# Two-stage transformer stack with modulated mixing, attention, recurrences and gated feed-forward

A Trainium2 kernel in raw Bass, and a series of changes to it. Each change is traced through the code, then its result is given.

The SP queue streams weight panels into the two slots of `raw`; ScalarE copies each into a high part `WH`, VectorE subtracts to get `WL`, and TensorE multiplies them with similarly split activations into PSUM banks. Each of the four `Engine` objects has a done semaphore, and for a counted instruction `Engine.do` returns a `Ticket` with the count that it reaches. A `Carry` holds the tickets of a buffer's or bank's last users, and `take` turns them into waits that stay in `pending` until `flush`. `Book.repeat` runs a loop body once dry to count increments, then emits it under `Fori`, where `take` refers back to the previous pass's ticket. SBUF tensors live in nested `ExitStack` scopes, so later stages reuse bytes, and `everyone()` supplies the tickets that separate the stages.

## The inputs

The reference program's inputs, by name, type and shape:

~~~text
x: float32 [1, 512, 1024]
c: float32 [1, 1024]
ctx: float32 [1, 256, 1024]
c_ctx: float32 [1024]
w_ada: float32 [2, 1024, 6144]
b_ada: float32 [2, 6144]
w_in: float32 [2, 1024, 2304]
w_four: float32 [2, 256, 256]
q_norm: float32 [2, 64]
k_norm: float32 [2, 64]
hg_lb_logits: float32 [2, 2, 256]
hg_norm: float32 [2, 64]
w_out: float32 [2, 1024, 1024]
w_gate: float32 [2, 1024, 2816]
w_up: float32 [2, 1024, 2816]
w_down: float32 [2, 2816, 1024]
final_norm: float32 [1024]
ffn1_w_gate_2: float32 [2, 1024, 2816]
ffn1_w_up_2: float32 [2, 1024, 2816]
ffn1_w_down_2: float32 [2, 2816, 1024]
ffn2_w_gate_2: float32 [2, 1024, 2816]
ffn2_w_up_2: float32 [2, 1024, 2816]
ffn2_w_down_2: float32 [2, 2816, 1024]
norm_pre_2: float32 [2, 3, 1024]
norm_post_2: float32 [2, 3, 1024]
ab_w_in_2: float32 [1, 1024, 2560]
ab_w_out_2: float32 [1, 1024, 1024]
lru_conv_w_2: float32 [1, 4, 512]
lru_conv_b_2: float32 [1, 512]
lru_gate_a_w_2: float32 [1, 8, 64, 64]
lru_gate_a_b_2: float32 [1, 8, 64]
lru_gate_x_w_2: float32 [1, 8, 64, 64]
lru_gate_x_b_2: float32 [1, 8, 64]
lru_lambda_2: float32 [1, 512]
c_w_in_2: float32 [1, 1024, 3072]
c_conv_w_2: float32 [1, 3, 1024]
c_w_out_2: float32 [1, 1024, 1024]
~~~

## The kernel

This version passes the check below. Parts that the changes do not touch are left out, as marked.

~~~python
from contextlib import ExitStack
import numpy as np
import concourse.bass as bass
from concourse import mybir
F32 = mybir.dt.float32
F32R = mybir.dt.float32r
U32 = mybir.dt.uint32
ALU = mybir.AluOpType
ACT = mybir.ActivationFunctionType
AX_X = mybir.AxisListType.X
P = 128
D = 1024
NC = D // P
SEQ, CTX = 512, 256
TOK = SEQ + CTX
BANK = 512
DEPTH = 2
HD = 64
DFF = 2816
GROUPS = [8, 8, 6]
PANEL = NC * 2 * P
EPS = 1e-6
MOD = 6 * NC
SH_A, SC_A, G_A, SH_F, SC_F, G_F = (NC * j for j in range(6))
UF, UQ, UK, UV, UFF, UFB, UI, UHQ, UG, UN = 0, 2, 6, 7, 8, 10, 12, 14, 16, 18
LEVELS = 7
SCALE = HD ** -0.5
NEG = -1e30
# ... lines 29 to 38 left out
COL, NCOL = column_map()
class Ticket:
    def __init__(self, sem, c, k=0, i=None):
        self.sem, self.c, self.k, self.i = sem, c, k, i
    def value(self):
        return self.i * self.k + self.c if self.k else self.c
    def at(self, step):
        return Ticket(self.sem, self.c + self.k * step)
# ... lines 47 to 51 left out
    def set(self, *t):
        self.t, self.stamp = list(t), self.book.loop
    def add(self, *t):
        if self.stamp is not self.book.loop:
            self.t = []
        self.t, self.stamp = self.t + list(t), self.book.loop
class Book:
    def __init__(self, nc):
        self.nc, self.engines, self.carries, self.loop, self.dry = nc, [], [], None, False
    def repeat(self, steps, body):
        if steps == 1:
            body(0)
            return
        before = [(c, list(c.t), c.stamp) for c in self.carries]
        base = {e: e.n for e in self.engines}
        known = {e: dict(e.known) for e in self.engines}
        self.loop, self.dry = {"guards": [], "final": {}, "per": {}, "i": None}, True
        loop = self.loop
        body(0)
        per = {e.sem: e.n - base[e] for e in self.engines}
        final = {c: list(c.t) for c in self.carries if c.stamp is loop}
        for c, t, stamp in before:
            c.t, c.stamp = t, stamp
        for e in self.engines:
            e.n, e.known = base[e], known[e]
        self.loop, self.dry = None, False
        for engine, carry in loop["guards"]:
            if carry in final:
                engine.wait(*carry.t)
        for e in self.engines:
            e.flush()
        with self.nc.Fori(0, steps) as i:
            loop.update(per=per, final=final, i=i)
            self.loop = loop
            body(i)
            for e in self.engines:
                e.flush()
        self.loop = None
        for c in self.carries:
            if c.stamp is loop:
                c.t, c.stamp = [t.at(steps - 1) for t in c.t], None
        for e in self.engines:
            assert e.n == base[e] + per[e.sem]
            e.n = base[e] + steps * per[e.sem]
            e.near = {}
class Engine:
    def __init__(self, book, engine, sem):
        self.book, self.e, self.sem, self.n, self.known, self.near = book, engine, sem, 0, {}, {}
        self.pending = []
        book.engines.append(self)
    def do(self, op, *args, inc=True, sem=None, **kw):
        if not self.book.dry:
            self.flush(op.__name__ in ("activation", "copy_predicated"))
            ins = op(*args, **kw)
            if sem is not None:
                ins.then_inc(sem, 1)
            elif inc:
                ins.then_inc(self.sem, 1)
        if sem is not None or not inc:
            return None
        self.n += 1
        loop = self.book.loop
        if loop is None:
            return Ticket(self.sem, self.n)
        return Ticket(self.sem, self.n, loop["per"].get(self.sem, 0), loop["i"])
    def wait(self, *tickets):
        if self.book.dry:
            return
        for t in tickets:
            if t is None:
                continue
            seen = self.near.get(t.sem) if t.k else self.known.get(t.sem)
            if t.k and (seen is None or seen[0] is not self.book.loop or seen[1] < t.c) or \
                    not t.k and (seen is None or seen < t.c):
                self.pending.append(t)
                if t.k:
                    self.near[t.sem] = (self.book.loop, t.c)
                else:
                    self.known[t.sem] = t.c
    def flush(self, fence=False):
        for t in self.pending:
            self.e.wait_ge(t.sem, t.value())
        if fence and any(t.k for t in self.pending):
            self.e.nop(nofuse=True)
        self.pending = []
    def take(self, carry):
        loop = self.book.loop
        if loop is None or carry.stamp is loop:
            self.wait(*carry.t)
        elif self.book.dry:
            loop["guards"].append((self, carry))
        elif carry in loop["final"]:
            self.wait(*[Ticket(t.sem, t.c - loop["per"][t.sem], loop["per"][t.sem], loop["i"])
                        if t.sem in loop["per"] else t for t in loop["final"][carry]])
        else:
            self.wait(*carry.t)
def ds(start, n):
    return slice(start, start + n) if isinstance(start, int) else bass.ds(start, n)
def program(nc, xT, cvec, cols, panels, ada_panels, w_four, lru_gates, mats, rope1, rope2, dft_x, dft_c, masks,
            causal, out, dbg=None, stop=None):
    n_panels = panels.shape[0] if stop is None else \
        dict(mix0=14, ffn0=48, mix1=62, ffn1=96, b00=130, b01=144, b02=178, b10=212, b11=228)[stop]
    stack = ExitStack()
    with stack:
        def sb(name, shape, dt=F32, scope=stack):
            return scope.enter_context(nc.sbuf_tensor(name, shape, dt))
        def semaphore(name):
            return stack.enter_context(nc.semaphore(name))
        book = Book(nc)
        T = Engine(book, nc.tensor, semaphore("tensor_done"))
        A = Engine(book, nc.scalar, semaphore("scalar_done"))
        V = Engine(book, nc.vector, semaphore("vector_done"))
        G = Engine(book, nc.gpsimd, semaphore("gpsimd_done"))
        SP = nc.sync
        te, ac, ve, gp = nc.tensor, nc.scalar, nc.vector, nc.gpsimd
        raw_in = [semaphore(f"panel_landed_{s}") for s in range(2)]
        high_done, low_done = semaphore("panel_high"), semaphore("panel_low")
        ada_in = [semaphore(f"ada_landed_{s}") for s in range(2)]
        X = sb("X", [P, NC, TOK])
        raw = sb("raw", [P, 2, PANEL])
        WH = [sb(f"WH{s}", [P, NC, 2 * P], F32R) for s in range(2)]
        WL = [sb(f"WL{s}", [P, NC, 2 * P], F32R) for s in range(2)]
        C = sb("C", [P, NCOL])
        M = sb("M", [P, mats.shape[1], P])
        mod = sb("mod", [P, DEPTH, MOD, 2])
        SQ = [sb(f"SQ{s}", [P, TOK]) for s in range(2)]
        RS = sb("RS", [P, TOK])
        PS = stack.enter_context(nc.psum_tensor("PS", [P, 8, BANK], F32))
        bank = [Carry(book) for _ in range(8)]
        c_SQ, c_RS, c_X, c_XN = [Carry(book), Carry(book)], Carry(book), Carry(book), Carry(book)
        ONES, EYE, BO, RQ, D0, D1, R0, R1, R2, DC, DS = (M[:, j, :] for j in range(11))
        stack.enter_context(nc.Block())
        loads = [0]
        def load(eng, *pairs):
            sem = semaphore(f"load_{loads[0]}")
            loads[0] += 1
            eng.flush()
            for dst, src in pairs:
                eng.e.dma_start(dst, src).then_inc(sem, 16)
            return Ticket(sem, 16 * len(pairs))
        def col(name, j=0, n=1):
            return C[:, ds(COL[name] + j, n)]
        def everyone(*engines):
            return [Ticket(e.sem, e.n) for e in (engines or (T, A, V, G))]
        for s in range(2):
            SP.dma_start(raw[:, s, :], panels[s]).then_inc(raw_in[s], 16)
        with nc.sync.Fori(1, n_panels // 2) as i:
            for s in range(2):
                SP.wait_ge(low_done, i * 2 + (s - 1))
                SP.dma_start(raw[:, s, :], panels[bass.ds(i * 2 + s, 1)].rearrange("a p n -> p (a n)"))\
                    .then_inc(raw_in[s], 16)
        t_const = load(G, (C[:], cols), (M[:], mats))
        t_cv_x = load(A, (X[:, :, :], xT))
        split_n = [0]
        used = [Carry(book), Carry(book)]
        def split(offset=0):
            n = split_n[0] + offset
            loop = book.loop
            k, i = (1, loop["i"]) if loop else (0, None)
            s = n % 2
            A.wait(Ticket(raw_in[s], 16 * (n // 2 + 1), 16 * k, i))
            A.take(used[s])
            A.do(ac.activation, WH[s].rearrange("p k n -> p (k n)"), raw[:, s, :], ACT.Copy, sem=high_done)
            V.wait(Ticket(high_done, n + 1, 2 * k, i))
            V.do(ve.tensor_tensor, WL[s].rearrange("p k n -> p (k n)"), raw[:, s, :],
                 WH[s].bitcast(F32).rearrange("p k n -> p (k n)"), ALU.subtract, sem=low_done)
        def panel(n_local, nk, rhs, ready, ctx, epilogue, p, last):
# ... lines 219 to 224 left out
            XH, XL = rhs
            for j in range(2):
                T.wait(Ticket(low_done, n + 1, k2, i))
                T.take(bank[j])
                if ctx:
# ... lines 230 to 244 left out
                epilogue(p * 2 + j, j, t)
        def gemm(n, nk, rhs, ready, ctx, epilogue, final=False, first=0):
            pairs = n // 2 - (1 if final else 0)
            if pairs == 1:
                for u in range(2):
                    panel(u, nk, rhs, ready, ctx, epilogue, first + u, False)
            elif pairs > 1:
                def body(i):
                    for u in range(2):
                        panel(u, nk, rhs, ready, ctx, epilogue, i * 2 + (first + u), False)
                book.repeat(pairs, body)
            split_n[0] += 2 * pairs
            left = n - 2 * pairs
            for u in range(left):
                panel(0, nk, rhs, ready, ctx, epilogue, first + 2 * pairs + u, final and u == left - 1)
                split_n[0] += 1
        def spans(ctx):
            return [(0, SEQ, 0), (SEQ, TOK, 1)] if ctx else [(0, SEQ, 0)]
        def mean_square(src, n, ctx):
            N = TOK if ctx else SEQ
            T.take(bank[6])
            T.take(bank[7])
            for c in range(n):
                u = c % 2
                A.take(c_SQ[u])
                A.take(c_X)
                t = A.do(ac.activation, SQ[u][:, 0:N], src(c)[:, 0:N], ACT.Square)
                T.wait(t)
                for a, b, q in spans(ctx):
                    t = T.do(te.matmul, PS[:, 6 + q, 0:b - a], ONES, SQ[u][:, a:b], start=c == 0, stop=c == n - 1)
                c_SQ[u].set(t)
            inverse_root(6, N, t)
        def inverse_root(b, N, t):
            V.wait(t)
            V.take(c_RS)
            flat = PS[:, b:b + 2, :].rearrange("p b n -> p (b n)")
            t = V.do(ve.tensor_scalar, RS[:, 0:N], flat[:, 0:N], EPS, None, ALU.add)
            bank[b].set(t)
            bank[b + 1].set(t)
            A.wait(t)
            t = A.do(ac.activation, RS[:, 0:N], RS[:, 0:N], ACT.Sqrt)
            V.wait(t)
            t = V.do(ve.reciprocal, RS[:, 0:N], RS[:, 0:N])
            c_RS.set(t)
            return t
        def normed(XH, XL, ctx, gain, shift, free):
            tickets = []
            V.wait(*free)
            A.wait(*free)
            for c in range(NC):
                u = c % 2
                V.take(c_SQ[u])
                V.take(c_RS)
                V.take(c_X)
                for a, b, q in spans(ctx):
                    t = V.do(ve.scalar_tensor_tensor, SQ[u][:, a:b], X[:, c, a:b], gain(c, q), RS[:, a:b],
                             ALU.mult, ALU.mult)
                A.wait(t)
                for a, b, q in spans(ctx):
                    t = A.do(ac.activation, XH[:, c, a:b], SQ[u][:, a:b], ACT.Identity,
                             bias=shift(c, q) if shift else 0.0)
                V.wait(t)
                for a, b, q in spans(ctx):
                    t = V.do(ve.scalar_tensor_tensor, XL[:, c, a:b], SQ[u][:, a:b], shift(c, q) if shift else 0.0,
                             XH[:, c, a:b].bitcast(F32), ALU.add, ALU.subtract)
                c_SQ[u].set(t)
                tickets.append(t)
            c_RS.add(t)
            c_X.add(t)
            return lambda k: [tickets[k]]
        def split_chunks(XH, XL, src, n, ctx, src_ready, free):
            tickets = []
            N = TOK if ctx else SEQ
            A.wait(*free)
            V.wait(*free)
            A.wait(*src_ready)
            V.wait(*src_ready)
            for c in range(n):
                t = A.do(ac.activation, XH[:, c, 0:N], src(c)[:, 0:N], ACT.Copy)
                V.wait(t)
                tickets.append(V.do(ve.tensor_tensor, XL[:, c, 0:N], src(c)[:, 0:N],
                                    XH[:, c, 0:N].bitcast(F32), ALU.subtract))
            return lambda k: [tickets[k]]
        def modulation(l, cv, t_cv):
            scope = ExitStack()
            ada_raw = sb(f"ada_raw_{l}", [P, 2, NC, 2 * P], F32, scope)
            A.wait(*everyone())
            def body(i):
                for s in range(2):
                    loop = book.loop
                    k, it = (16, loop["i"]) if loop else (0, None)
                    A.take(c_ada[s])
                    if not book.dry:
                        A.flush()
                        ac.dma_start(ada_raw[:, s, :, :].rearrange("p k n -> p (k n)"),
                                     ada_panels[bass.ds(i * 2 + (l * MOD // 2 + s), 1)]
                                     .rearrange("a p n -> p (a n)")).then_inc(ada_in[s], 16)
                    T.wait(Ticket(ada_in[s], 16 * (l * MOD // 4 + 1), k, it))
                    T.wait(t_cv)
                    T.take(bank[4 + s])
                    for j in range(2):
                        for k_ in range(NC):
                            t = T.do(te.matmul, PS[:, 4 + s, j * 2:j * 2 + 2], ada_raw[:, s, k_, j * P:(j + 1) * P],
                                     cv[:, k_, :], start=k_ == 0, stop=k_ == NC - 1, inc=k_ == NC - 1 and j == 1)
                    c_ada[s].set(t)
                    V.wait(t)
                    V.wait(t_const)
                    bias = C[:, ds(i * 4 + (COL["b_ada"] + l * MOD + 2 * s), 2)].unsqueeze(2).broadcast_to([P, 2, 2])
                    t = V.do(ve.tensor_tensor, mod[:, l, ds(i * 4 + 2 * s, 2), :],
                             PS[:, 4 + s, 0:4].rearrange("p (a b) -> p a b", a=2), bias, ALU.add)
                    bank[4 + s].set(t)
            book.repeat(MOD // 4, body)
            t = Ticket(V.sem, V.n)
            V.wait(t)
            for sc in (SC_A, SC_F):
                t = V.do(ve.tensor_scalar, mod[:, l, sc:sc + NC, :], mod[:, l, sc:sc + NC, :], 1.0, None, ALU.add)
            A.wait(t)
            V.wait(t)
            scope.close()
        c_ada = [Carry(book), Carry(book)]
        def ffn(tag, ctx, gain, shift, down, final=False):
            N = TOK if ctx else SEQ
            with ExitStack() as scope:
                XH = sb(f"XH_{tag}", [P, NC, N], F32R, scope)
                XL = sb(f"XL_{tag}", [P, NC, N], F32R, scope)
                HH = sb(f"HH_{tag}", [P, NC, N], F32R, scope)
                HL = sb(f"HL_{tag}", [P, NC, N], F32R, scope)
                GA = [sb(f"GA{s}_{tag}", [P, N], F32, scope) for s in range(1)]
                mean_square(lambda c: X[:, c, :], NC, ctx)
                ready = normed(XH, XL, ctx, gain, shift, everyone())
                c_GA, c_hid = Carry(book), Carry(book)
                for g, nk in enumerate(GROUPS):
                    hid = Carry(book)
                    def gate_up(c, j, t, hid=hid):
                        if j == 0:
                            A.wait(t)
                            A.take(c_GA)
                            for a, b, q in spans(ctx):
                                ta = A.do(ac.activation, GA[0][:, a:b], PS[:, 2 * q, 0:b - a], ACT.Silu)
                                bank[2 * q].set(ta)
                            c_GA.set(ta)
                            return
                        m = c_of(c)
                        V.wait(t)
                        V.take(c_GA)
                        for a, b, q in spans(ctx):
                            tv = V.do(ve.tensor_tensor, GA[0][:, a:b], PS[:, 2 * q + 1, 0:b - a], GA[0][:, a:b],
                                      ALU.mult)
                            bank[2 * q + 1].set(tv)
                        A.wait(tv)
                        ta = A.do(ac.activation, HH[:, ds(m, 1), :], GA[0][:, :].unsqueeze(1), ACT.Copy)
                        V.wait(ta)
                        tv = V.do(ve.tensor_tensor, HL[:, ds(m, 1), :], GA[0][:, :].unsqueeze(1),
                                  HH[:, ds(m, 1), :].bitcast(F32), ALU.subtract)
                        c_GA.set(tv)
                        hid.set(tv)
                    def c_of(c):
                        return half[0]
                    half = [0]
                    panel_epilogue(nk, (XH, XL), ready, ctx, gate_up, half)
                    t_hid = hid.t
                    def ready_h(k, nk=nk, t_hid=t_hid):
                        return t_hid if k == nk - 1 else [Ticket(V.sem, t_hid[0].c - per_chunk(ctx))]
                    gemm(NC // 2, nk, (HH, HL), ready_h, ctx, lambda c, j, t, g=g: down(c, g, j, t),
                         final=final and g == len(GROUPS) - 1)
                return everyone()
        def per_chunk(ctx):
            return 3 if ctx else 2
        def panel_epilogue(nk, rhs, ready, ctx, gate_up, half):
            pairs = nk // 2
            def body(i):
                for u in range(2):
                    half[0] = i * 2 + u
                    panel(u, NC, rhs, ready, ctx, gate_up, 0, False)
            book.repeat(pairs, body)
            split_n[0] += nk
        def add_to_x(l, g_col, ctx):
            def down(c, g, j, t):
                V.wait(t)
                V.take(c_X)
                for a, b, q in spans(ctx):
                    t = V.do(ve.scalar_tensor_tensor, X[:, ds(c, 1), a:b], PS[:, ds(2 * q + j, 1), 0:b - a],
                             mod[:, l, ds(c + g_col, 1), q:q + 1].rearrange("p a b -> p (a b)"),
                             X[:, ds(c, 1), a:b], ALU.mult, ALU.add)
                    bank[2 * q + j].set(t)
                c_X.set(t)
            return down
        def head_norm(dst, src, N, gain, src_t):
            A.wait(*src_t)
            A.take(c_SQ[0])
            t = A.do(ac.activation, SQ[0][:, 0:N], src, ACT.Square)
            T.wait(t)
            T.take(bank[6])
            T.take(bank[7])
            for a in range(0, N, BANK):
                b = min(N, a + BANK)
                t = T.do(te.matmul, PS[:, 6 + a // BANK, 0:b - a], BO, SQ[0][:, a:b], start=True, stop=True)
            c_SQ[0].set(t)
            inverse_root(6, N, t)
            V.take(c_RS)
            t = V.do(ve.scalar_tensor_tensor, dst, src, gain, RS[:, 0:N], ALU.mult, ALU.mult)
            c_RS.add(t)
            return t
        def rope(dst, src, N, tab, direct, rotate, t_src, t_dst):
            cos, sin = tab
            T.wait(*t_src)
            T.take(bank[6])
            T.take(bank[7])
            for a in range(0, N, BANK):
                b = min(N, a + BANK)
                t = T.do(te.matmul, PS[:, 6 + a // BANK, 0:b - a], rotate, src[:, a:b], start=True, stop=True)
            rot = PS[:, 6:8, :].rearrange("p b n -> p (b n)")
            V.wait(t, *t_dst)
            t = V.do(ve.tensor_tensor, dst, rot[:, 0:N], sin[:, 0:N], ALU.mult)
            if direct is not None:
                T.wait(t)
                for a in range(0, N, BANK):
                    b = min(N, a + BANK)
                    td = T.do(te.matmul, PS[:, 6 + a // BANK, 0:b - a], direct, src[:, a:b], start=True, stop=True)
                V.wait(td)
            plain = src if direct is None else rot[:, 0:N]
            V.take(c_SQ[1])
            V.wait(*t_src)
            t2 = V.do(ve.tensor_tensor, SQ[1][:, 0:N], plain, cos[:, 0:N], ALU.mult)
            bank[6].set(t2)
            bank[7].set(t2)
            V.wait(t2)
            t = V.do(ve.tensor_tensor, dst, dst, SQ[1][:, 0:N], ALU.add)
            c_SQ[1].set(t)
            return t
        def attend(scope, tag, dest, n_chunks, prep, tiles, K, Vt, groups, t_kv, t_mask, mask):
            QR = sb(f"QR_{tag}", [P, TOK], F32, scope)
            PB = [sb(f"PB{s}_{tag}", [P, TOK], F32, scope) for s in range(2)]
            PT = [sb(f"PT{s}_{tag}", [P, TOK], F32, scope) for s in range(2)]
            OT = [sb(f"OT{s}_{tag}", [P, P], F32, scope) for s in range(2)]
# ... lines 480 to 485 left out
            for grp in range(groups):
                kv_of = (lambda c: grp) if groups > 1 else (lambda c: c)
                def body(i, grp=grp):
# ... lines 489 to 493 left out
                    def scores(x):
# ... lines 495 to 505 left out
                        S = PS[:, 2 * b:2 * b + 2, :].rearrange("p b n -> p (b n)")[:, 0:nk]
# ... lines 507 to 580 left out
                book.repeat(n_chunks // groups, body)
        def token_major(dst, src, n, t_src, t_dst):
            T.wait(*t_src)
            A.wait(*t_dst)
            for j in range(n):
                b = 4 + j % 2
                T.take(bank[b])
                t = T.do(te.transpose, PS[:, b, 0:P], src(j), EYE)
                A.wait(t)
                t = A.do(ac.activation, dst(j), PS[:, b, 0:P], ACT.Copy)
                bank[b].set(t)
            return t
        def fourier(l, U, ctx, t_in):
            with ExitStack() as scope:
                AB = sb(f"AB_{l}", [P, TOK // P, 2, 2, P], F32, scope)
                WF = sb(f"WF_{l}", [P, 2, 2 * P], F32, scope)
                Z = sb(f"Z_{l}", [P, 2, SEQ], F32, scope)
                FX = sb(f"FX_{l}", [P, 2, SEQ // P, SEQ], F32, scope)
                FC = sb(f"FC_{l}", [P, 2, CTX // P, CTX], F32, scope)
                G.wait(*t_in)
# ... lines 601 to 616 left out
                for a, n, tab in ((0, SEQ, FX), (SEQ, CTX, FC))[:2 if ctx else 1]:
# ... lines 618 to 628 left out
                    for m in range(2):
                        T.take(bank[2 + m])
                        for fc in range(2):
                            t = T.do(te.matmul, PS[:, 2 + m, 0:n], WF[:, fc, m * P:(m + 1) * P], Z[:, fc, 0:n],
                                     start=fc == 0, stop=fc == 1)
                        V.wait(t)
                        tz = V.do(ve.tensor_copy, U[:, UF + m, a:a + n], PS[:, 2 + m, 0:n])
                        bank[2 + m].set(tz)
                    V.wait(t)
            return everyone()
        def attention1(l, U, ctx, t_in):
            with ExitStack() as scope:
                tab = sb(f"rope_{l}", [P, 2, TOK], F32, scope)
                KK = sb(f"KK_{l}", [P, 2, TOK], F32, scope)
                VT = sb(f"VT_{l}", [P, TOK // P, P], F32, scope)
                qn = sb(f"qn_{l}", [P, TOK], F32, scope)
                for e in (T, A, V, G):
                    e.wait(*t_in)
                t_tab = load(G, (tab[:], rope1))
                T.wait(t_tab)
                V.wait(t_tab)
                cs = (tab[:, 0, :], tab[:, 1, :])
                t_k = head_norm(qn[:], U[:, UK, :], TOK, col("k_norm", l), [])
                for kv, (direct, rotate) in enumerate(((D0, R0), (D1, R1))):
                    t_kk = rope(KK[:, kv, :], qn[:, :], TOK, cs, direct, rotate, [t_k], [])
                t_v = token_major(lambda j: VT[:, j, :], lambda j: U[:, UV, j * P:(j + 1) * P], TOK // P, [], [])
                c_qn = Carry(book)
                c_qn.set(t_kk)
                N = TOK if ctx else SEQ
                def prep(QR, c):
                    V.take(c_qn)
                    src = U[:, ds(c + UQ, 1), 0:N].rearrange("p a n -> p (a n)")
                    t = head_norm(qn[:, 0:N], src, N, col("q_norm", l), [])
                    t = rope(QR[:, 0:N], qn[:, 0:N], N, cs, None, RQ, [t], [])
                    c_qn.set(t)
                    return t
                tiles = [(q, 0, TOK, False) for q in range(0, SEQ, P)]
                if ctx:
                    tiles += [(q, SEQ, CTX, False) for q in range(SEQ, TOK, P)]
                attend(scope, f"a{l}", lambda c, q0: U[:, ds(c + UQ, 1), q0:q0 + P], 4, prep, tiles,
                       lambda hp, kv, k0, n: KK[hp, kv, k0:k0 + n],
                       lambda kv, h, kt: VT[:, kt, kv * HD:(kv + 1) * HD], 2, [t_kk, t_v], None, None)
            return everyone()
        def hgrn(l, U, ctx, t_in):
            NT = TOK // P
            with ExitStack() as scope:
                cum = sb(f"cum_{l}", [P, 2, 2, TOK], F32, scope)
                E = [sb(f"E{d}_{l}", [P, LEVELS + 2, 2, P], F32, scope) for d in range(2)]
                VT = sb(f"hVT_{l}", [P, NT, 2 * P], F32, scope)
                VS = [sb(f"VS{d}_{l}", [P, 2 * P], F32, scope) for d in range(2)]
                KT = [sb(f"KT{d}_{l}", [P, 2 * P], F32, scope) for d in range(2)]
                att = [sb(f"att{d}_{l}", [P, 2, 2, P], F32, scope) for d in range(2)]
                MK = sb(f"MK_{l}", [P, 2, LEVELS, P], U32, scope)
                S = [sb(f"S{d}_{l}", [P, 2, P], F32, scope) for d in range(2)]
# ... lines 683 to 685 left out
                O = sb(f"O_{l}", [P, 2, TOK], F32, scope)
# ... lines 687 to 735 left out
                N = TOK if ctx else SEQ
# ... lines 737 to 764 left out
                def halves(ap, h):
                    return ap.rearrange("p f (b t) -> p f b t", t=2 * h)
# ... lines 767 to 866 left out
                                     PS[hp, 4 + d, 2 * P + fc * P + hf * HD:2 * P + fc * P + (hf + 1) * HD],
                                     ALU.mult, ALU.add)
                    c_S[d].set(t)
                    c_el[d].set(t)
                    bank[4 + d].set(t)
                nx, nctx = SEQ // P, CTX // P
                def ctx_body(i):
                    step(0, i + nx, ctx)
                    step(1, i * -1 + (NT - 1), ctx)
                def x_body(i):
                    step(0, i, True)
                    step(1, i * -1 + (nx - 1), True)
                book.repeat(nctx, ctx_body)
                book.repeat(nx, x_body)
                A.wait(*c_O.t)
                for fc in range(2):
                    t_g = A.do(ac.activation, U[:, UG + fc, 0:N], U[:, UG + fc, 0:N], ACT.Silu)
                    t = head_norm(O[:, fc, 0:N], O[:, fc, 0:N], N, col("hg_norm", l), c_O.t)
                    V.wait(t, t_g)
                    V.do(ve.tensor_tensor, U[:, 6 + fc, 0:N], O[:, fc, 0:N], U[:, UG + fc, 0:N], ALU.mult)
            return everyone()
        def checkpoint(name):
            if dbg is not None and name in dbg:
                sem = semaphore("dbg_" + name)
                t = everyone()
                G.wait(*t)
                G.flush()
                gp.dma_start(dbg[name], X[:, :, :]).then_inc(sem, 16)
                for e in (T, A, V, G):
                    e.wait(Ticket(sem, 16))
            return stop == name
        def finish(wait):
            for e in (T, V, G):
                e.flush()
            outs = semaphore("out_landed")
# ... lines 902 to 905 left out
        with ExitStack() as first:
            cv = sb("cv", [P, NC, 2], F32, first)
            t = load(A, (cv[:], cvec))
            A.wait(t)
            t_cv = A.do(ac.activation, cv[:], cv[:], ACT.Silu)
            A.wait(t_cv_x, t_const)
            V.wait(t_cv_x, t_const)
            T.wait(t_const)
            mean_square(lambda c: X[:, c, :], NC, True)
            modulation(0, cv, t_cv)
            split(0)
            for l in range(DEPTH):
                full = l < DEPTH - 1
                if l:
                    modulation(l, cv, t_cv)
                def gain_of(j, l=l):
                    return lambda c, q: mod[:, l, j + c, q:q + 1]
                with ExitStack() as mixing:
                    U = sb(f"U_{l}", [P, UN, TOK], F32, mixing)
                    with ExitStack() as scope:
                        XH = sb(f"XHp_{l}", [P, NC, TOK], F32R, scope)
                        XL = sb(f"XLp_{l}", [P, NC, TOK], F32R, scope)
                        free = everyone()
                        if l:
                            mean_square(lambda c: X[:, c, :], NC, True)
                        ready = normed(XH, XL, True, gain_of(SC_A), gain_of(SH_A), free)
                        def project(ctx):
                            def epilogue(c, j, t):
                                A.wait(t)
                                ta = A.do(ac.activation, U[:, ds(c, 1), 0:SEQ], PS[:, j:j + 1, 0:SEQ], ACT.Copy)
                                bank[j].set(ta)
                                if ctx:
                                    V.wait(t)
                                    tv = V.do(ve.tensor_copy, U[:, ds(c, 1), SEQ:TOK], PS[:, 2 + j:3 + j, 0:CTX])
                                    bank[2 + j].set(tv)
                            return epilogue
                        if full:
                            gemm(UN // 2, NC, (XH, XL), ready, True, project(True))
                        else:
                            gemm(UK // 2, NC, (XH, XL), ready, False, project(False))
# ... lines 946 to 950 left out
                    with ExitStack() as scope:
                        N = TOK if full else SEQ
                        XH = sb(f"XHo_{l}", [P, NC, N], F32R, scope)
                        XL = sb(f"XLo_{l}", [P, NC, N], F32R, scope)
# ... lines 955 to 961 left out
                if checkpoint(f"ffn{l}"):
                    finish(everyone())
                    return
            mean_square(lambda c: X[:, c, :], NC, False)
            V.take(c_RS)
            V.take(c_X)
            for c in range(NC):
                t = V.do(ve.scalar_tensor_tensor, X[:, c, 0:SEQ], X[:, c, 0:SEQ], col("final", c), RS[:, 0:SEQ],
                         ALU.mult, ALU.mult)
            c_RS.add(t)
            c_X.set(t)
        def post_norm(src, g, half, ready):
            A.wait(*ready)
            V.wait(*ready)
            mean_square(src, NC, False)
            V.take(c_RS)
            t = V.do(ve.tensor_scalar, col("post", g * NC, NC), col("post", g * NC, NC), 0.5 if half else 1.0, None,
                     ALU.mult)
            V.wait(t)
            V.take(c_X)
            for c in range(NC):
                u = c % 2
                V.take(c_SQ[u])
                t = V.do(ve.scalar_tensor_tensor, SQ[u][:, 0:SEQ], src(c)[:, 0:SEQ], col("post", g * NC + c),
                         RS[:, 0:SEQ], ALU.mult, ALU.mult)
                V.wait(t)
                t = V.do(ve.tensor_tensor, X[:, c, 0:SEQ], X[:, c, 0:SEQ], SQ[u][:, 0:SEQ], ALU.add)
                c_SQ[u].set(t)
            c_RS.add(t)
            c_X.set(t)
        def pre_gain(g):
            return lambda c, q: col("pre", g * NC + c)
        def store(dst, evict=True):
            def epilogue(c, j, t):
                A.wait(t)
                ta = A.do(ac.activation, dst(c), PS[:, j:j + 1, :], ACT.Copy)
                bank[j].set(ta)
            return epilogue
        def ffn2(tag, g, final=False):
            with ExitStack() as scope:
                Y = sb(f"Y_{tag}", [P, NC, SEQ], F32, scope)
                c_Y = Carry(book)
                c_Y.set(*everyone())
                def down(c, grp, j, t):
                    V.wait(t)
                    V.take(c_Y)
                    y = Y[:, ds(c, 1), :]
                    if grp == 0:
                        t = V.do(ve.tensor_copy, y, PS[:, j:j + 1, :])
                    else:
                        t = V.do(ve.tensor_tensor, y, PS[:, j:j + 1, :], y, ALU.add)
                    bank[j].set(t)
                    c_Y.set(t)
                ffn(tag, False, pre_gain(g), None, down, final)
                post_norm(lambda c: Y[:, c, :], g, True, c_Y.t)
        def attention2(U, t_in):
            with ExitStack() as scope:
                tab = sb("rope2_t", [P, 2, SEQ], F32, scope)
                cm = sb("cm", [P, P], F32, scope)
                KR = sb("KR2", [P, SEQ], F32, scope)
                VT = sb("VT2", [P, SEQ // P, 4 * P], F32, scope)
                for e in (T, A, V, G):
                    e.wait(*t_in)
                t_tab = load(G, (tab[:], rope2), (cm[:], causal))
                V.wait(t_tab)
                cs = (tab[:, 0, :], tab[:, 1, :])
                t_v = token_major(lambda j: VT[:, j // 4, (j % 4) * P:(j % 4 + 1) * P],
                                  lambda j: U[:, 8 + j % 4, (j // 4) * P:(j // 4 + 1) * P], 4 * (SEQ // P), [], [])
                def prep(QR, c):
                    rope(KR[:], U[:, ds(c + 4, 1), :].rearrange("p a n -> p (a n)"), SEQ, cs, None, R2, [], [])
                    return rope(QR[:, 0:SEQ], U[:, ds(c, 1), :].rearrange("p a n -> p (a n)"), SEQ, cs, None, R2,
                                [], [])
                tiles = [(q, 0, q + P, True) for q in range(0, SEQ, P)]
                attend(scope, "m", lambda c, q0: U[:, ds(c, 1), q0:q0 + P], 4, prep, tiles,
                       lambda hp, kv, k0, n: KR[hp, k0:k0 + n],
                       lambda kv, h, kt: VT[:, kt, ds(kv * P + h * HD, HD)], 1, [t_v], t_tab, cm[:])
            return everyone()
        def lru(U, t_in):
            with ExitStack() as scope:
                WG = sb("WG", [P, 2, 4, P], F32, scope)
                xc = [sb(f"xc{s}", [P, SEQ], F32, scope) for s in range(2)]
                r_, i_, u_, a_ = ([sb(f"lru_{n}{s}", [P, SEQ], F32, scope) for s in range(2)] for n in "riua")
                sp_ = sb("sp_", [P, 4], F32, scope)
                sq_ = sb("sq_", [P, 4], F32, scope)
                for e in (T, A, V, G):
                    e.wait(*t_in)
                t_w = load(G, (WG[:], lru_gates))
                t = A.do(ac.activation, sp_[:], col("lam", 0, 4), ACT.Abs)
                A.wait(t)
                t = A.do(ac.activation, sp_[:], sp_[:], ACT.Exp, scale=-1.0)
# ... lines 1052 to 1061 left out
                for c in range(4):
# ... lines 1063 to 1095 left out
                    A.wait(t1)
                    t = A.do(ac.activation, u_[s][:], u_[s][:], ACT.Sqrt)
                    V.wait(t, t2)
                    t = V.do(ve.tensor_tensor, u_[s][:], u_[s][:], i_[s][:], ALU.mult)
                    V.wait(t)
                    t = V.do(ve.tensor_tensor_scan, r_[s][:], a_[s][:], u_[s][:], 0.0, ALU.mult, ALU.add)
                    V.wait(t, t_gelu)
                    t = V.do(ve.tensor_tensor, U[:, 4 + c, :], r_[s][:], U[:, 16 + c, :], ALU.mult)
                    c_u[s].set(t)
            return everyone()
        def short_conv(U, t_in):
            with ExitStack() as scope:
                y = [sb(f"y{s}", [P, SEQ], F32, scope) for s in range(2)]
                c_y = [Carry(book), Carry(book)]
                V.wait(*t_in)
                for c in range(NC):
                    s = c % 2
                    cx = U[:, 16 + c, :]
                    t = V.do(ve.tensor_tensor, cx, cx, U[:, 8 + c, :], ALU.mult)
                    V.wait(t)
                    V.take(c_y[s])
                    t = V.do(ve.tensor_scalar, y[s][:], cx, col("c_conv", 2 * NC + c), None, ALU.mult)
                    for back in range(1, 3):
                        V.wait(t)
                        t = V.do(ve.scalar_tensor_tensor, y[s][:, back:SEQ], cx[:, 0:SEQ - back],
                                 col("c_conv", (2 - back) * NC + c), y[s][:, back:SEQ], ALU.mult, ALU.add)
                    V.wait(t)
                    t = V.do(ve.tensor_tensor, U[:, c, :], U[:, c, :], y[s][:], ALU.mult)
                    c_y[s].set(t)
            return everyone()
        for l in range(DEPTH):
# ... lines 1127 to 1131 left out
            with ExitStack() as mixing:
                U = sb(f"U2_{l}", [P, n_in, SEQ], F32, mixing)
                with ExitStack() as scope:
                    XH = sb(f"XHq_{l}", [P, NC, SEQ], F32R, scope)
                    XL = sb(f"XLq_{l}", [P, NC, SEQ], F32R, scope)
                    free = everyone()
                    mean_square(lambda c: X[:, c, :], NC, False)
                    ready = normed(XH, XL, False, pre_gain(3 * l + 1), None, free)
                    gemm(n_in // 2, NC, (XH, XL), ready, False, store(lambda c: U[:, ds(c, 1), :]))
                if l == 0:
                    t = attention2(U, everyone())
                    t = lru(U, t)
                else:
                    t = short_conv(U, everyone())
                with ExitStack() as scope:
                    XH = sb(f"XHr_{l}", [P, NC, SEQ], F32R, scope)
                    XL = sb(f"XLr_{l}", [P, NC, SEQ], F32R, scope)
# ... lines 1149 to 1168 left out
def block_diagonal(a):
    m = np.zeros((P, P), np.float32)
    m[:HD, :HD] = m[HD:, HD:] = a
    return m
# ... lines 1173 to 1219 left out
def column_panels(w):
# ... lines 1221 to 1224 left out
    return w.reshape(n // 256, P, PANEL)
def ffn_panels(gate, up, down):
    both = np.concatenate([gate.reshape(D, DFF // P, P), up.reshape(D, DFF // P, P)], 2).reshape(D, 2 * DFF)
    both = column_panels(both)
# ... lines 1229 to 1265 left out
def kernel(**inputs):
# ... lines 1267 to 1270 left out
    args = {n: nc.dram_tensor(f"in_{n}", v.shape, mybir.dt.from_np(v.dtype), kind="ExternalInput").ap()
            for n, v in arrays.items()}
    out = nc.dram_tensor("out_0", (P, NC, SEQ), F32, kind="ExternalOutput").ap()
# ... lines 1274 to 1278 left out
~~~

## The check

Each version is built for the chip and then run in the instruction-level simulator with its race detector on. The run must end, and the outputs must be finite and agree with the reference within bounds. A version can fail by a data race (a PSUM bank conflict among them), a semaphore race, a deadlock, NaN or inf, wrong values, a read of memory that it has not written, or a refusal by the build. The simulator fills memory that was never written with NaN and refuses most reads of bytes that still belong to an earlier tile.

## Change 1, to the kernel above

This one passes the check and is taken as given; a later change starts from it.

~~~diff
--- before.py
+++ after.py
@@ -345,7 +345,11 @@
                     for j in range(2):
                         for k_ in range(NC):
                             t = T.do(te.matmul, PS[:, 4 + s, j * 2:j * 2 + 2], ada_raw[:, s, k_, j * P:(j + 1) * P],
-                                     cv[:, k_, :], start=k_ == 0, stop=k_ == NC - 1, inc=k_ == NC - 1 and j == 1)
+                                     cv[:, k_, :], start=k_ == 0, stop=k_ == NC - 1, inc=k_ == NC - 1 and j == 1) \
+                                if not (k_ == 0 and j == 0) else \
+                                (T.take(bank[4 + s]),
+                                 T.do(te.matmul, PS[:, 4 + s, 0:2], ada_raw[:, s, 0, 0:P], cv[:, 0, :],
+                                      start=True, stop=False, inc=False))[1]
                     c_ada[s].set(t)
                     V.wait(t)
                     V.wait(t_const)
~~~

## Change 2, on top of change 1

~~~diff
--- before.py
+++ after.py
@@ -176,6 +176,7 @@
         mod = sb("mod", [P, DEPTH, MOD, 2])
         SQ = [sb(f"SQ{s}", [P, TOK]) for s in range(2)]
         RS = sb("RS", [P, TOK])
+        eps = sb("eps", [P, 1])
         PS = stack.enter_context(nc.psum_tensor("PS", [P, 8, BANK], F32))
         bank = [Carry(book) for _ in range(8)]
         c_SQ, c_RS, c_X, c_XN = [Carry(book), Carry(book)], Carry(book), Carry(book), Carry(book)
@@ -202,6 +203,7 @@
                     .then_inc(raw_in[s], 16)
         t_const = load(G, (C[:], cols), (M[:], mats))
         t_cv_x = load(A, (X[:, :, :], xT))
+        t_eps = V.do(ve.memset, eps[:], EPS)
         split_n = [0]
         used = [Carry(book), Carry(book)]
         def split(offset=0):
@@ -277,8 +279,10 @@
         def inverse_root(b, N, t):
             V.wait(t)
             V.take(c_RS)
+            A.wait(t_eps)
             flat = PS[:, b:b + 2, :].rearrange("p b n -> p (b n)")
-            t = V.do(ve.tensor_scalar, RS[:, 0:N], flat[:, 0:N], EPS, None, ALU.add)
+            t = A.do(ac.activation, RS[:, 0:N], flat[:, 0:N], ACT.Sqrt, bias=eps[:]) if False else \
+                V.do(ve.tensor_scalar, RS[:, 0:N], flat[:, 0:N], EPS, None, ALU.add)
             bank[b].set(t)
             bank[b + 1].set(t)
             A.wait(t)
@@ -331,6 +335,7 @@
             A.wait(*everyone())
             def body(i):
                 for s in range(2):
+                    n = l * MOD // 4 + 0 if False else l * (MOD // 4) + s // 2
                     loop = book.loop
                     k, it = (16, loop["i"]) if loop else (0, None)
                     A.take(c_ada[s])
@@ -341,7 +346,6 @@
                                      .rearrange("a p n -> p (a n)")).then_inc(ada_in[s], 16)
                     T.wait(Ticket(ada_in[s], 16 * (l * MOD // 4 + 1), k, it))
                     T.wait(t_cv)
-                    T.take(bank[4 + s])
                     for j in range(2):
                         for k_ in range(NC):
                             t = T.do(te.matmul, PS[:, 4 + s, j * 2:j * 2 + 2], ada_raw[:, s, k_, j * P:(j + 1) * P],
@@ -661,11 +665,15 @@
                 N = TOK if ctx else SEQ
                 def prep(QR, c):
                     V.take(c_qn)
-                    src = U[:, ds(c + UQ, 1), 0:N].rearrange("p a n -> p (a n)")
-                    t = head_norm(qn[:, 0:N], src, N, col("q_norm", l), [])
+                    t = head_norm(qn[:, 0:N].unsqueeze(1), U[:, ds(c + UQ, 1), 0:N], N, col("q_norm", l), []) \
+                        if False else head_norm3(c)
+                    V.wait(t)
                     t = rope(QR[:, 0:N], qn[:, 0:N], N, cs, None, RQ, [t], [])
                     c_qn.set(t)
                     return t
+                def head_norm3(c):
+                    src = U[:, ds(c + UQ, 1), 0:N].rearrange("p a n -> p (a n)")
+                    return head_norm(qn[:, 0:N], src, N, col("q_norm", l), [])
                 tiles = [(q, 0, TOK, False) for q in range(0, SEQ, P)]
                 if ctx:
                     tiles += [(q, SEQ, CTX, False) for q in range(SEQ, TOK, P)]
~~~

The change adds an `eps` buffer with a memset and a wait on it, removes the earlier of two `T.take(bank[4 + s])` calls, and moves the query `head_norm` call into `head_norm3` with an added `V.wait(t)`. Two things are to be checked: whether the remaining take precedes every pass's first write of bank `4 + s`, and whether `vector_done` tickets stay right with the added memset and waits.

The tuple at `k_ == 0 and j == 0` evaluates `T.take(bank[4 + s])` and then `T.do`, whose `flush` emits all pending waits before the matmul. That matmul is the first of its pass to touch bank `4 + s`. The dry pass records one guard per `s` for this take. In the real pass `take` subtracts the two vector increments of a pass, so TensorE waits for the previous pass's read of that bank. Every later matmul of the group follows on the same queue.

The memset goes through `V.do` outside any loop: it increments `vector_done` once and raises `V.n` to 1. All later `vector_done` tickets derive from `V.n` and shift together; `per_chunk` is a difference and is unaffected. `A.wait(t_eps)` asks for count 1, first in the opening `mean_square`; afterwards `known` drops it. The `if False` branches emit nothing. `head_norm3` makes the same call as before and is bound before `attend` runs `prep`. The added `V.wait(t)` names an earlier VectorE instruction, so it can be met, and it adds no increment.

Verdict: it passes the check.

Result: the version passed the check.

## Change 3, on top of change 2

~~~diff
--- before.py
+++ after.py
@@ -349,11 +349,7 @@
                     for j in range(2):
                         for k_ in range(NC):
                             t = T.do(te.matmul, PS[:, 4 + s, j * 2:j * 2 + 2], ada_raw[:, s, k_, j * P:(j + 1) * P],
-                                     cv[:, k_, :], start=k_ == 0, stop=k_ == NC - 1, inc=k_ == NC - 1 and j == 1) \
-                                if not (k_ == 0 and j == 0) else \
-                                (T.take(bank[4 + s]),
-                                 T.do(te.matmul, PS[:, 4 + s, 0:2], ada_raw[:, s, 0, 0:P], cv[:, 0, :],
-                                      start=True, stop=False, inc=False))[1]
+                                     cv[:, k_, :], start=k_ == 0, stop=k_ == NC - 1, inc=k_ == NC - 1 and j == 1)
                     c_ada[s].set(t)
                     V.wait(t)
                     V.wait(t_const)
~~~

The change folds the specially written first matmul in `modulation` back into the general `T.do` call, and the `T.take(bank[4 + s])` beside it goes too. Two things are to be checked: whether the first matmul of each pass keeps its operands, flags and `inc`, and whether some remaining wait orders that matmul after the vector engine's read of the same bank in the previous pass.

With `j` and `k_` both 0, the general call yields `PS[:, 4 + s, 0:2]`, `ada_raw[:, s, 0, 0:P]`, `cv[:, 0, :]`, `start` true, `stop` false and `inc` false. These equal the literals, so the arithmetic and the single `tensor_done` increment per `s` are unchanged. In the version it starts from, the tuple also held the only `T.take(bank[4 + s])` of the body.

What TensorE still waits for is `ada_in[s]` and `t_cv`. The DMA behind `ada_in[s]` follows `A.take(c_ada[s])`, a ticket of TensorE's own previous matmul; ScalarE takes nothing from VectorE inside the loop. The vector read of `PS[:, 4 + s, 0:4]` waits for that same matmul, so it and the DMA run unordered. Vector instructions before the first call number three: the `eps` memset and two in `inverse_root`. `A.wait(*everyone())` carries those to TensorE. The fourth reads bank 4 at `i` = 0, and the matmul of `i` = 1 writes bank 4 with no order after it, which the Trainium skill's PSUM page forbids.

Verdict: it fails with a data race.

Result: the version failed with a data race.

~~~text
PsumBankConflict: PSUM bank conflict (core 0): PE WRITE(PS) and the earlier DVE READ(PS) both use PSUM bank 4, partitions 0-31, and nothing orders them: the earlier instruction is DVE instruction #4 and engine PE is only synchronized with DVE instructions through #3. Two engines may not access one 2048-byte PSUM bank within the same 32-partition quadrant at the same time, reads included and whether or not their bytes overlap (here partitions 0-127 on DVE and 0-127 on PE): the bank is one single-ported RAM per partition and the hardware does not arbitrate. On trn2 the NEFF runs to completion and NRT reports TRAINIUM_NC_ERROR_TYPE_PSUM_COLLISION (NRT_EXEC_COMPLETED_WITH_ERR, code 1004), a colliding read can return corrupted data and a colliding Activation or DVE write is mostly dropped; measured for every pairing of a PE write, an Activation read or write and a DVE read or write in one block, clean across quadrants and across banks. Order the two with a semaphore wait, or put them on different banks. (neuron-cc's scheduler fences such pairs, in a pass concourse does not run; Tile serializes the accesses to each PSUM bank.)
[cut]
~~~

## Change 4, to the kernel above

~~~diff
--- before.py
+++ after.py
@@ -176,6 +176,7 @@
         mod = sb("mod", [P, DEPTH, MOD, 2])
         SQ = [sb(f"SQ{s}", [P, TOK]) for s in range(2)]
         RS = sb("RS", [P, TOK])
+        eps = sb("eps", [P, 1])
         PS = stack.enter_context(nc.psum_tensor("PS", [P, 8, BANK], F32))
         bank = [Carry(book) for _ in range(8)]
         c_SQ, c_RS, c_X, c_XN = [Carry(book), Carry(book)], Carry(book), Carry(book), Carry(book)
@@ -185,7 +186,6 @@
         def load(eng, *pairs):
             sem = semaphore(f"load_{loads[0]}")
             loads[0] += 1
-            eng.flush()
             for dst, src in pairs:
                 eng.e.dma_start(dst, src).then_inc(sem, 16)
             return Ticket(sem, 16 * len(pairs))
@@ -193,15 +193,15 @@
             return C[:, ds(COL[name] + j, n)]
         def everyone(*engines):
             return [Ticket(e.sem, e.n) for e in (engines or (T, A, V, G))]
-        for s in range(2):
-            SP.dma_start(raw[:, s, :], panels[s]).then_inc(raw_in[s], 16)
-        with nc.sync.Fori(1, n_panels // 2) as i:
+        with nc.sync.Fori(0, n_panels // 2) as i:
             for s in range(2):
-                SP.wait_ge(low_done, i * 2 + (s - 1))
+                SP.wait_ge(low_done, i * 2 + (s - 1) if s else i * 2 - 1 + 0) if False else None
+                SP.wait_ge(low_done, i * 2 + s)
                 SP.dma_start(raw[:, s, :], panels[bass.ds(i * 2 + s, 1)].rearrange("a p n -> p (a n)"))\
                     .then_inc(raw_in[s], 16)
         t_const = load(G, (C[:], cols), (M[:], mats))
         t_cv_x = load(A, (X[:, :, :], xT))
+        t_eps = V.do(ve.memset, eps[:], EPS)
         split_n = [0]
         used = [Carry(book), Carry(book)]
         def split(offset=0):
~~~

The change loads all panels in one loop from 0 that waits for `low_done` at `i * 2 + s`, removes `eng.flush()` from `load`, and adds an `eps` buffer with a memset. Two things are to be checked: whether the new `low_done` thresholds let every panel load without overwriting a `raw` slot in use, and whether each DMA of `load` is issued after its engine's pending waits.

Panel `2 * i + s` goes to slot `s`, last used by panel `2 * i + s - 2`. The wait `low_done` >= `i * 2 + s` means that panels up to `2 * i + s - 1` have been split, one more than the slot needs. At `i` = 0 the thresholds are 0 and 1: panel 0 loads freely, its split raises `low_done` to 1, and panel 1 follows. The `if False` line emits no wait, so `raw` is safe.

`Engine.wait` only appends to `pending`; `flush` emits the waits. `attention1` calls `e.wait(*t_in)` for G and then `load(G, (tab[:], rope1))`, which now calls `eng.e.dma_start` with those tickets still in `pending`. `tab` is the first allocation of its scope above `U`, in the place that `XHp_0` held before its scope closed. The gpsimd queue can therefore write `rope_0` while `normed` is filling chunk 0 of `XHp_0` on ScalarE: `tab` takes 6144 bytes per partition, and `XH[:, 0, 0:512]` covers its first 2048. `t_tab` can also be satisfied before those activations overwrite the table.

Verdict: it fails with a data race.

Result: the version failed with a data race.

~~~text
RaceCondition: Single-core race (core 0)
WRITE(XHp_0) without proper synchronization with prior op WRITE(rope_0) that updates load_4 to 16, but this WRITE only waited on load_4 >= 0. The prior op is SDMA packets on SWDGE queue 0 (qPoolDynamic) engines 0,1,2,3,4,5,6,7,8,9,10,11,12,13,14,15 (#5 on engine 0).
Prior Instruction I-963 :  PL DMACopy out=[dt.float32@rope_0_set:[[1536, 128], [1, 1536]]] in=[dt.float32@in_rope1_set:[[1536, 128], [1, 1536]]] queue=qPoolDynamic mode=Copy oob_is_err=True cce_op=AluOpType.bypass single_packet=False ant_dge_precooked=False  update:S[load_4]+=16
[cut]
~~~
